# A change to a kernel

A Trainium2 kernel in Tile. Each change is traced through the code before it is run; then its result is given, and at the end why.

## The reference

~~~python
import jax, jax.numpy as jnp
from jax import lax
import numpy as np
D_MODEL = 1024
BATCH = 1
SEQ = 2048
DEPTH = 1
D_MIX = D_MODEL
HEAD_DIM = 64
ATTN_WIDTH = D_MIX // 2
ATTN_HEADS = ATTN_WIDTH // HEAD_DIM
CONV_DIM = D_MIX - ATTN_WIDTH
CONV_GROUPS = 8
CONV_K = 3
D_FF = 2816
BLOCK_Q = 128
EPS = 1e-6
N_MOD = 6
IN_SPLITS = (ATTN_WIDTH, 2 * ATTN_WIDTH, 3 * ATTN_WIDTH, 3 * ATTN_WIDTH + ATTN_HEADS,
             3 * ATTN_WIDTH + ATTN_HEADS + CONV_DIM, 3 * ATTN_WIDTH + ATTN_HEADS + 2 * CONV_DIM)
D_IN = 3 * ATTN_WIDTH + ATTN_HEADS + 3 * CONV_DIM
kernel_name = "hymba_fox_shortconv_convffn_adaln"
def rmsnorm(x, g):
    xf = x.astype(jnp.float32)
    xf = xf * lax.rsqrt(jnp.mean(xf * xf, axis=-1, keepdims=True) + EPS)
    return (xf * g.astype(jnp.float32)).astype(x.dtype)
def causal_dwconv(u, w):
    s = u.shape[1]
    up = jnp.pad(u, ((0, 0), (CONV_K - 1, 0), (0, 0)))
    y = w[0] * up[:, 0:s]
    for k in range(1, CONV_K):
        y = y + w[k] * up[:, k:k + s]
    return y
def forgetting_attention(q, k, v, logf):
    b, s, h, dh = q.shape
    fcum = jnp.cumsum(logf, axis=1)
    fcum = jnp.transpose(fcum, (0, 2, 1))
    scale = 1.0 / np.sqrt(dh)
    outs = []
    for i in range(s // BLOCK_Q):
        q0, q1 = i * BLOCK_Q, (i + 1) * BLOCK_Q
        qb = q[:, q0:q1]
        kb = k[:, :q1]
        vb = v[:, :q1]
        logits = jnp.einsum('bqhd,bkhd->bhqk', qb, kb).astype(jnp.float32) * scale
        logits = logits + fcum[:, :, q0:q1, None] - fcum[:, :, None, :q1]
        q_pos = q0 + jnp.arange(BLOCK_Q)
        k_pos = jnp.arange(q1)
        causal = k_pos[None, :] <= q_pos[:, None]
        logits = jnp.where(causal[None, None], logits, -jnp.inf)
        p = jax.nn.softmax(logits, axis=-1).astype(v.dtype)
        outs.append(jnp.einsum('bhqk,bkhd->bqhd', p, vb))
    return jnp.concatenate(outs, axis=1)
def hybrid_layer(x, c_act, w_ada, b_ada, norm1_g, w_in, b_forget, q_norm_g, k_norm_g,
                 conv_mix_w, w_out, norm2_g, w_up, ffn_conv_w, w_down):
    b, s, _ = x.shape
    mod = (c_act @ w_ada + b_ada)[:, None, :]
    sh1, sc1, g1, sh2, sc2, g2 = jnp.split(mod, N_MOD, axis=-1)
    h = rmsnorm(x, norm1_g) * (1 + sc1) + sh1
    proj = h @ w_in
    q, k, v, fg, xin, bg, cg = jnp.split(proj, IN_SPLITS, axis=-1)
    q = rmsnorm(q.reshape(b, s, ATTN_HEADS, HEAD_DIM), q_norm_g)
    k = rmsnorm(k.reshape(b, s, ATTN_HEADS, HEAD_DIM), k_norm_g)
    v = v.reshape(b, s, ATTN_HEADS, HEAD_DIM)
    logf = jax.nn.log_sigmoid((fg + b_forget).astype(jnp.float32))
    attn = forgetting_attention(q, k, v, logf).reshape(b, s, ATTN_WIDTH)
    conv = bg * causal_dwconv(cg * xin, conv_mix_w)
    mixed = jnp.concatenate([attn, conv], axis=-1)
    x = x + g1 * (mixed @ w_out)
    h2 = rmsnorm(x, norm2_g) * (1 + sc2) + sh2
    u = causal_dwconv(h2 @ w_up, ffn_conv_w)
    u_gate, u_val = jnp.split(u, 2, axis=-1)
    y = (jax.nn.silu(u_gate) * u_val) @ w_down
    return x + g2 * y
def setup_inputs(seed: int = 0) -> dict:
    key = jax.random.key(seed)
    ks = jax.random.split(key, 16)
    f32 = jnp.float32
    nrm = lambda k, shape, std: jax.random.normal(k, shape, f32) * std
    return {
        "x": nrm(ks[0], (BATCH, SEQ, D_MODEL), 1.0),
        "c": nrm(ks[1], (BATCH, D_MODEL), 1.0),
        "w_ada": nrm(ks[2], (DEPTH, D_MODEL, N_MOD * D_MODEL), 0.5 * D_MODEL ** -0.5),
        "b_ada": nrm(ks[3], (DEPTH, N_MOD * D_MODEL), 0.02),
        "norm1_g": 1.0 + nrm(ks[4], (DEPTH, D_MODEL), 0.02),
        "w_in": nrm(ks[5], (DEPTH, D_MODEL, D_IN), D_MODEL ** -0.5),
        "b_forget": jax.random.uniform(ks[6], (DEPTH, ATTN_HEADS), f32, 1.0, 4.0),
        "q_norm_g": 1.0 + nrm(ks[7], (DEPTH, HEAD_DIM), 0.02),
        "k_norm_g": 1.0 + nrm(ks[8], (DEPTH, HEAD_DIM), 0.02),
        "conv_mix_w": nrm(ks[9], (DEPTH, CONV_K, CONV_DIM), CONV_K ** -0.5),
        "w_out": nrm(ks[10], (DEPTH, D_MIX, D_MODEL), D_MIX ** -0.5),
        "norm2_g": 1.0 + nrm(ks[11], (DEPTH, D_MODEL), 0.02),
        "w_up": nrm(ks[12], (DEPTH, D_MODEL, 2 * D_FF), D_MODEL ** -0.5),
        "ffn_conv_w": nrm(ks[13], (DEPTH, CONV_K, 2 * D_FF), CONV_K ** -0.5),
        "w_down": nrm(ks[14], (DEPTH, D_FF, D_MODEL), D_FF ** -0.5),
    }
def reference(x, c, w_ada, b_ada, norm1_g, w_in, b_forget, q_norm_g, k_norm_g,
              conv_mix_w, w_out, norm2_g, w_up, ffn_conv_w, w_down):
    c_act = jax.nn.silu(c)
    for l in range(DEPTH):
        x = hybrid_layer(x, c_act, w_ada[l], b_ada[l], norm1_g[l], w_in[l], b_forget[l],
                         q_norm_g[l], k_norm_g[l], conv_mix_w[l], w_out[l], norm2_g[l],
                         w_up[l], ffn_conv_w[l], w_down[l])
    return x
_drawn_inputs = setup_inputs
def setup_inputs(seed=0):
    import zlib
    import numpy as np
    out = dict(_drawn_inputs(seed))
    spreads = {}
    factors = {'norm1_g': 6.038,
     'q_norm_g': 200.0,
     'k_norm_g': 200.0,
     'norm2_g': 63.172,
     'b_forget': 57.136}
    for name, (base, spread) in spreads.items():
        noise = np.random.default_rng([zlib.crc32(name.encode()), seed]).standard_normal(out[name].shape)
        drawn = base * np.exp(spread * noise) if base else spread * noise
        out[name] = __import__('jax').numpy.asarray(drawn.astype(out[name].dtype))
    for name, factor in factors.items():
        out[name] = (out[name] * factor).astype(out[name].dtype)
    return out
~~~

## The kernel

This version passes the check below. Parts that the changes do not touch are left out, as marked.

~~~python
from contextlib import ExitStack
from itertools import chain
import concourse.bass as bass
import concourse.tile as tile
from concourse import mybir
from concourse.masks import make_identity
from concourse._compat import with_exitstack
F32 = mybir.dt.float32
F32R = mybir.dt.float32r
F16 = mybir.dt.float16
BF16 = mybir.dt.bfloat16
I32 = mybir.dt.int32
# ... lines 13 to 17 left out
P = 128
S = 2048
D = 1024
H = 8
# ... lines 22 to 25 left out
NT = S // P
# ... lines 27 to 60 left out
):
# ... lines 62 to 76 left out
    nf_sc = dram.tile([H, S], F32, name="nf_sc")
# ... lines 78 to 106 left out
    bf_b = const.tile([P, H], F32, name="bf_b")
    fg = const.tile([P, H, NT], F32, name="fg")
# ... lines 109 to 115 left out
        yield V.tensor_scalar(b, v.bitcast(I32), 1, None, op0=ALU.logical_shift_right)
# ... lines 117 to 128 left out
    def mm3(acc, ah, al, bh, bl, first, last, pin=True):
        for a, b, st, sp in ((ah, bh, first, False), (ah, bl, False, False), (al, bh, False, last)):
            ins = T.matmul(acc, lhsT=a, rhs=b, start=st, stop=sp)
            if pin:
                K(ins)
    st = ExitStack()
    end = ctx.enter_context(ExitStack())
    with ExitStack() as ph:
        wpool = ph.enter_context(tc.tile_pool(name="wpool", bufs=8))
        ps_t = ph.enter_context(tc.tile_pool(name="ps_t", bufs=2, space=PSUM))
        ps_m = ph.enter_context(tc.tile_pool(name="ps_m", bufs=6, space=PSUM))
# ... lines 140 to 173 left out
        def weight_group(srcs, shape, tag, at_once=1):
# ... lines 175 to 179 left out
            def steps():
# ... lines 181 to 190 left out
                next(chain)
                yield
                yield
                next(chain, None)
# ... lines 195 to 209 left out
        def conv_group(j):
            return weight_group(
                [
                    w_in[hf * 512 : (hf + 1) * 512, col + j * P : col + (j + 1) * P].rearrange("(k p) n -> p k n", p=P)
                    for col in (3 * AW + H, 3 * AW + H + 2 * CD, 3 * AW + H + CD) for hf in range(2)
# ... lines 215 to 217 left out
        with ExitStack() as pa:
# ... lines 219 to 233 left out
            hf0 = [ha.tile([P, 512], F32, name=f"hf{k}") for k in range(KD)]
# ... lines 235 to 254 left out
            def modulation(j, other=()):
# ... lines 256 to 263 left out
                raw = wpool.tile([P, LINES], F32, tag="wr", name="wvr")[:, 0 : AW + H]
                rv.append(raw)
                nc.sync.dma_start(raw, w_in[j * P : (j + 1) * P, 2 * AW : 3 * AW + H])
                acc = [wap_pool.tile([P, 2 * P], F32, tag=f"mo{e}", name="acc", bufs=2) for e in range(2)]
                for k in range(KD):
                    a = acc[k % 2]
# ... lines 270 to 279 left out
                for s in range(2):
                    for e in range(2):
                        K(T.matmul(
                            pmod[:, s : s + 1], lhsT=acc[e][:, s * P : (s + 1) * P], rhs=ones[:, 0:1], start=e == 0, stop=e == 1
# ... lines 284 to 289 left out
                hi, lo = [wpool.tile([P, LINES], F32R, tag=t, name=t)[:, 0 : AW + H] for t in ("wh", "wl")]
                A.activation(hi, raw, AF.Copy)
                V.tensor_tensor(lo, raw, hi.bitcast(F32), op=ALU.subtract)
                weigh(raw, AW + H, wsum[:, j : j + 1])
# ... lines 294 to 308 left out
            def transpose_in(ch, k):
# ... lines 310 to 312 left out
                hf32 = ap.tile([P, 512], F32, tag="hf", name="hf32", bufs=2) if ch else hf0[k]
# ... lines 314 to 320 left out
            def value_products(pv, ch, t, k):
                ah, al = [h[:, t * P : (t + 1) * P] for h in ((h_hi[k][ch], h_lo[k][ch]) if ch else h0[k])]
                for n in range(2):
                    bh, bl = [w[:, n * 260 : (n + 1) * 260] for w in (wv16 if ch else wv)[k]]
                    mm3(pv[n][:, 0:260], ah, al, bh, bl, k == 0, k == KD - 1)
# ... lines 326 to 328 left out
            def first_scales():
# ... lines 330 to 338 left out
                next(chain)
                yield
                next(chain, None)
# ... lines 342 to 345 left out
                for k in range(KD):
                    t = ap.tile([P, 2 * LINES], F16, tag="wv", name="wv16", bufs=8)
                    pair = t[:, 0 : AW + H], t[:, LINES : LINES + AW + H]
# ... lines 349 to 359 left out
            for k in range(KD + 2):
                if k < KD:
                    modulation(k, () if k else normalize(0))
                if 0 < k <= KD:
                    if k == KD:
                        next(first)
# ... lines 366 to 368 left out
                if k == KD - 1:
                    load_x(1)
                    load_x(2)
                    next(first)
                if k == KD:
                    norms = normalize(1)
                    next(norms)
                if k >= 2:
                    for t in range(3):
                        value_products(early[t], 0, t, k - 2)
                        if k == KD and t == 1:
                            next(first)
            wap.__exit__(None, None, None)
            alloc_h(ph.enter_context(tc.tile_pool(name="hb", bufs=1)), (0, 1))
            next(first)
# ... lines 384 to 393 left out
            for ch in range(4):
# ... lines 395 to 398 left out
                for t in range(4):
# ... lines 400 to 404 left out
                    else:
                        pv = [ps_m.tile([P, 512], F32, tag="mm", name="pv") for _ in range(2)]
                        for k in range(KD):
                            value_products(pv, ch, t, k)
                            if (i, k) == (3, 0):
                                next(first)
# ... lines 411 to 432 left out
                    if i >= 4:
                        next(group)
                    if i >= 12:
                        next(group)
# ... lines 437 to 445 left out
        bp = ph.enter_context(tc.tile_pool(name="bp", bufs=2))
# ... lines 447 to 468 left out
        blk = bp.tile([P, H, NT], F32, tag="s_", name="blk", bufs=1)
        G.affine_select(
            out=blk, in_=ones.rearrange("p (h t) -> p h t", h=H), pattern=[[-NT, H], [0, NT]],
            compare_op=ALU.is_ge, fill=0.0, base=0, channel_multiplier=1,
        )
        G.affine_select(
            out=blk, in_=blk, pattern=[[NT, H], [1, NT]], compare_op=ALU.is_gt, fill=0.0, base=0, channel_multiplier=-1,
        )
        G.affine_select(
            out=blk, in_=blk, pattern=[[NT, H], [0, NT]], compare_op=ALU.is_ge, fill=0.0, base=NT - 1,
# ... lines 479 to 528 left out
        def value_tile(i):
            vt = bp.tile([P, AW], F32, tag="tf", name="vt")
            nc.sync.dma_start(vt, v_sc[i * P : (i + 1) * P, :])
            def split():
                vo = bp.tile([P, H, P], F16, tag="th", name="vo")
# ... lines 534 to 547 left out
        def project(w, units, col, gain, dst_hi, dst_lo, hooks, lull, group):
# ... lines 549 to 563 left out
            for i in range(NT):
                ch, t = divmod(i, 4)
                acc = ps_m.tile([P, 512], F32, tag="mm", name="acc")
                for k in range(KD):
                    ah, al = h_hi[k][ch][:, t * P : (t + 1) * P], h_lo[k][ch][:, t * P : (t + 1) * P]
                    mm3(acc, ah, al, w[k][0], w[k][1], k == 0, k == KD - 1)
# ... lines 570 to 573 left out
                next(group)
                a3 = acc.rearrange("p (h d) -> p h d", d=DH)
                sq = bp.tile([P, 512], F32, tag="z", name="sq")
                A.activation(sq, acc, AF.Square)
                r = bp.tile([P, 16], F32, tag="r", name="r")[:, 0:H]
                V.tensor_reduce(r, sq.rearrange("p (h d) -> p h d", d=DH), axis=AX.X, op=ALU.add)
                V.tensor_scalar(r, r, 1.0 / DH, units[1], op0=ALU.mult, op1=ALU.add)
                rsqrt(bp, r, H, "rq")
                qn = bp.tile([P, H, DH], F32, tag="qn", name="qn", bufs=4)
                V.tensor_tensor(qn, a3, r.unsqueeze(2).broadcast_to([P, H, DH]), op=ALU.mult)
# ... lines 584 to 601 left out
        def modulate(col, q, wms):
            acc = bp.tile([P, 256], F32, tag="mo", name="mo", bufs=2)
            for k, wm in enumerate(wms):
                if k == 0:
                    V.tensor_scalar(acc, wm, cact[:, 0:1], None, op0=ALU.mult)
                else:
                    V.scalar_tensor_tensor(acc, wm, cact[:, k : k + 1], acc, op0=ALU.mult, op1=ALU.add)
            def columns():
                pm = ps_t.tile([P, 512], F32, tag="tr", name="pm")
                for u in range(2):
                    K(T.matmul(
                        pm[:, u : u + 1], lhsT=acc[:, u * P : (u + 1) * P], rhs=ones[:, 0:1], start=True, stop=True
# ... lines 614 to 622 left out
            def rows():
                o = (0 if col == 2 * D else D) + q * 256
                pm = ps_t.tile([P, 512], F32, tag="tr", name="pm")
                K(T.matmul(pm[:, 0:256], lhsT=ones, rhs=acc, start=True, stop=True))
# ... lines 627 to 747 left out
        for j in range(4):
# ... lines 749 to 753 left out
            for ch in range(4):
# ... lines 755 to 764 left out
                for name in ("x", "c", "b"):
                    pr[name] = ps_m.tile([P, 512], F32, tag="mm", name="pr")
                    for k in range(KD):
                        wh, wl = w[name][k // 4]
                        mm3(pr[name], wh[:, k % 4, :], wl[:, k % 4, :], h_hi[k][ch], h_lo[k][ch], k == 0, k == KD - 1)
# ... lines 770 to 773 left out
                    if j < 3:
                        next(convs[j + 1][2])
                    next(wsums)
# ... lines 777 to 788 left out
                elif j == 3:
                    next(scales)
# ... lines 791 to 800 left out
    fb = end.enter_context(tc.tile_pool(name="fb", bufs=1))
# ... lines 802 to 812 left out
    order = (4, 5, 6, 7, 0, 1, 2, 3)
    wo, kept, src, wps, mp = {}, {}, {}, {}, {}
    def load_out(n):
        hf, k = n // 8, order[n % 8]
        n0 = hf * 512
        wo[k, hf] = t = fb.tile([P, 512], F32, tag=f"wo{k}{hf}", name="wo")
        K(nc.sync.dma_start(t, w_out[k * P : (k + 1) * P, n0 : n0 + 512]))
        if n == 0:
            wo["junk"] = fb.tile([P, 1024], BF16, tag="src7", name="junk")
        return (
            lambda: K(G.tensor_tensor(t, t, gates[:, n0 : n0 + 512], op=ALU.mult)),
            lambda: K(A.activation(wo["junk"][:, 0:512], t, AF.Abs, accum_out=sums[:, n : n + 1])),
        )
    def out_scales(pool):
        K(V.tensor_reduce(om[:, 0:1], vmax, axis=AX.X, op=ALU.max))
        K(V.scalar_tensor_tensor(om[:, 0:1], vi, 32768.0, om[:, 0:1], op0=ALU.mult, op1=ALU.max))
        K(V.tensor_reduce(om[:, 1:2], sums, axis=AX.X, op=ALU.max))
        yield
        gm = rim[0:2, 22:24]
        pt = pool.tile([P, 512], F32, tag="x", name="pt")
        K(T.transpose(pt[0:2, 0:P], om, ident))
        top = rim[0:2, 24:25]
        K(V.tensor_reduce(top, pt[0:2, 0:P], axis=AX.X, op=ALU.max))
        K(V.tensor_tensor(gm, ident[0:2, 0:2], top.broadcast_to([2, 2]), op=ALU.mult))
        yield
        pt = pool.tile([P, 512], F32, tag="x", name="pt")
        K(T.matmul(pt[:, 0:2], lhsT=ones[0:2, :], rhs=gm, start=True, stop=True))
        s0, s1 = pt[:, 0:2], pt[:, 2:4]
        b0, b1 = s0.bitcast(I32), s1.bitcast(I32)
        K(V.tensor_scalar(s1, s0, 2.0**-40, 2.0**60, op0=ALU.max, op1=ALU.min))
        K(V.tensor_scalar(b0, b1, 0x7F800000, None, op0=ALU.bitwise_and))
        K(V.reciprocal(s1, s0))
        K(V.tensor_scalar(b0, b1, 0x7F800000, None, op0=ALU.bitwise_and))
        K(V.tensor_scalar(osc, s0, 16384.0, None, op0=ALU.mult))
        yield
        K(V.tensor_tensor(oinv, osc[:, 0:1], osc[:, 1:2], op=ALU.mult))
        K(V.reciprocal(oinv, oinv))
        yield
    def load_mixed(Q, i):
        k, cols = order[i], slice(Q * 512, (Q + 1) * 512)
        src[Q, k] = fb.tile([P, 512], F32, tag=f"src{i}", name="src")
        K(nc.sync.dma_start(src[Q, k], m_at[k][:, cols] if k < 4 else m_cv[k - 4][:, cols]))
    def scaled_pair(tile, raw, scale):
        hi, lo = tile[:, 0:512], tile[:, 512:1024]
        K(A.activation(hi, raw, AF.Copy, scale=scale))
        K(V.scalar_tensor_tensor(lo, raw, scale, hi, op0=ALU.mult, op1=ALU.subtract))
        return hi, lo
    def prepare(Q, hf, i):
        k = order[i]
        if Q == 0:
            if (hf, i // 2) not in wps:
                wps[hf, i // 2] = fq.tile([P, 2048], F16, tag=("hi", "lo")[hf], name="wp", bufs=4)
            n0 = i % 2 * 1024
            wps["k", k, hf] = scaled_pair(wps[hf, i // 2][:, n0 : n0 + 1024], wo[k, hf], osc[:, 1:2])
        if hf == 0:
            mp[Q, k] = scaled_pair(fb.tile([P, 1024], F16, tag=f"wo{k}{Q % 2}", name="mp"), src[Q, k], osc[:, 0:1])
            if Q < 3:
                load_mixed(Q + 1, i)
    def mixed(pool):
        todo = [(Q, hf, i) for Q in range(4) for hf in range(2) for i in range(8)]
        early = pool.tile([P, 4096], F16, tag="at", name="early")
        k = order[0]
        wps["k", k, 0] = scaled_pair(early[:, 0:1024], wo[k, 0], osc[:, 1:2])
        mp[0, k] = scaled_pair(early[:, 1024:2048], src[0, k], osc[:, 0:1])
        later = [*todo[1:6], todo[0], *todo[6:]]
        ready = 0
        yield
        for n, (Q, hf, i) in enumerate(todo):
            n0, k = hf * 512, order[i]
            rows = [slice((Q * 4 + t) * P, (Q * 4 + t + 1) * P) for t in range(4)]
            while ready < min(n + (2 if n < 6 else 3 if n < 14 else 5), 64):
                prepare(*later[ready])
                ready += 1
            if hf == 0 and i == 2:
                if Q < 3:
                    kept[Q] = [wide_temp()[:, 0:D] if Q == 1 else raw_tile() for _ in range(4)]
                    for xp, r in zip(kept[Q], rows):
                        K(nc.sync.dma_start(xp, x[r, :]))
            if Q == 3 and i == 2:
                kept[3] = [fb.tile([P, 512], F32, tag=f"src{4 * hf + t}", name="x_q") for t in range(4)]
                for xp, r in zip(kept[3], rows):
# ... lines 894 to 904 stand in the diff
                    K(V.scalar_tensor_tensor(xp, acc[t], oinv, xp, op0=ALU.mult, op1=ALU.add))
                    if Q == 3:
                        G.dma_start(x1_sc[Q * 4 + t][:, n0 : n0 + 512], xp)
                    elif hf:
                        G.dma_start(x1_sc[Q * 4 + t], kept[Q][t])
            yield
    with ExitStack() as ph:
        cs = ph.enter_context(tc.tile_pool(name="cs", bufs=6))
        cp = ph.enter_context(tc.tile_pool(name="cp", bufs=2))
        ps_s = st.enter_context(tc.tile_pool(name="ps_s", bufs=4, space=PSUM, side="right"))
        ps_x = ph.enter_context(tc.tile_pool(name="ps_x", bufs=3, space=PSUM))
        ps_o = ph.enter_context(tc.tile_pool(name="ps_o", bufs=1, space=PSUM))
        def load_values(pr):
            v16 = cp.tile([P, NT, 2, P], F16, tag="v16", name="v16")
            src = v16_sc[pr].rearrange("(t p) a d -> p t a d", p=P)
            return v16, [lambda t=t: nc.sync.dma_start(v16[:, t : t + 4], src[:, t : t + 4]) for t in range(0, NT, 4)]
        v16 = []
        tile, steps = load_values(0)
        for step in steps:
            step()
        v16.append(tile)
        ring = ps_o.tile([P, 512], F32, name="po").rearrange("p (a b d) -> p a b d", b=2, d=DH)
        rings = [ring[:, a] for a in range(4)]
        chunks = []
        heads = {0: head}
        for h in range(H):
            for u in range(NT // 2):
                rows = [], []
                for p, i in enumerate((NT - 1 - u, u)):
                    w = (i + 1) * P
                    for c0 in range(0, w, 512):
                        rows[p].append((h, u, p, i, c0, min(w - c0, 512), c0 + 512 >= w))
                for n in range(4):
                    chunks += [r[n] for r in rows if n < len(r)]
        products = []
        def product(g):
            if len(products) > g:
                return
            while len(products) < min(g + GROUP, len(chunks)):
                h, u, _, i, c0, cw, last = chunks[len(products)]
                kk, qh, ql, nf = heads[h]
                qt = slice(i * P, (i + 1) * P)
                ps = ps_s.tile([P, 512], F32, tag="s", name="ps")
                K(T.matmul(ps[:, 0:cw], lhsT=qh[:, qt], rhs=kk[:, c0 : c0 + cw], start=True, stop=False))
                K(T.matmul(ps[:, 0:cw], lhsT=ql[:, qt], rhs=kk[:, c0 : c0 + cw], start=False, stop=not last))
                if last:
                    K(T.matmul(ps[:, cw - P : cw], lhsT=ident_b, rhs=maskb, start=False, stop=True))
                products.append(ps)
        taken[0] = 0
        tops = [cs.tile([P, 2, 4], F32, name=f"top{u}", bufs=1) for u in range(NT // 2)]
        for top in tops:
            G.memset(top, -3.0e38)
        def scores(un):
            nf = heads[un["h"]][3]
            un["s"] = s_t = cs.tile([P, WU], F32, tag="s", name="s_t", bufs=3)
            mx = tops[un["u"]]
            if un["u"] % 2 == 0:
                un["ll"] = cs.tile([P, 4], F32, tag="l", name="l", bufs=6)
            else:
                un["ll"] = units[-2]["ll"]
            un["l"] = un["ll"][:, 2 * (un["u"] % 2) : 2 * (un["u"] % 2) + 2]
            un["parts"] = [(NT - 1 - un["u"], NT - un["u"], 0), (un["u"], un["u"] + 1, NT - un["u"])]
            while taken[0] < len(chunks) and chunks[taken[0]][:2] == (un["h"], un["u"]):
                _, _, p, i, c0, cw, last = chunks[taken[0]]
                o0 = p * (NT - un["u"]) * P
                product(taken[0] + LEAD)
                ps = products[taken[0]]
                products[taken[0]] = None
                taken[0] += 1
                g = c0 // 512
                K(V.tensor_tensor_reduce(
                    out=s_t[:, o0 + c0 : o0 + c0 + cw], in0=ps[:, 0:cw], in1=nf[:, c0 : c0 + cw], scale=1.0,
                    scalar=-3.0e38,
                    op0=ALU.add, op1=ALU.max, accum_out=mx[:, p, g : g + 1],
                ))
                yield
            un["mx"] = cs.tile([P, 2], F32, tag="mx", name="mx")
            K(V.tensor_reduce(un["mx"], mx, axis=AX.X, op=ALU.max))
        def weights(un):
            s_t = un["s"]
# ... lines 985 to 1021 left out
                yield
        def values(un):
            near, far = un["t"]
            h = un["h"]
            rings.append(rings.pop(0))
            po2 = rings[0]
            for p, (i, n, b0) in enumerate(un["parts"]):
                po = po2[:, p, :]
                for b in range(n):
                    g = b0 + b
                    t = near[:, :, g, :] if g < WB else far[:, :, g - WB, :]
                    v = v16[h // 2][:, b, h % 2, :]
                    vh, vl = v[:, 0:DH], v[:, DH:P]
                    K(T.matmul(po, lhsT=t[:, 0, :], rhs=vh, start=b == 0, stop=False))
                    K(T.matmul(po, lhsT=t[:, 0, :], rhs=vl, start=False, stop=False))
                    K(T.matmul(po, lhsT=t[:, 1, :], rhs=vh, start=False, stop=b == n - 1))
                    if b % 4 == 3:
                        yield
            u = un["u"]
            if u < 6:
                if u != 3:
                    yield
                divide(un)
        def divide(un):
            h, u, po2 = un["h"], un["u"], rings[0]
            o = un["at"][:, NT - 1 - u : u - 1 if u else None : 2 * u + 1 - NT, (h % 2) * DH : (h % 2 + 1) * DH]
            K(V.tensor_tensor(o, po2, un["l"].unsqueeze(2).broadcast_to([P, 2, DH]), op=ALU.mult))
        def divide_early(un):
            for _ in range(4):
                yield
            if un["u"] >= 6:
                divide(un)
        def store(at, pr, chs):
            for ch in chs:
                pt = ps_x.tile([P, 512], F32, tag="x", name="pt")
                for t in range(4):
                    K(T.transpose(pt[:, t * P : (t + 1) * P], at[:, ch * 4 + t, :], ident))
                if pr < 3:
                    tm = fb.tile([P, 512], F32, tag=f"src{ch}", name="tm")
                else:
                    tm = cp.tile([P, 1024], F32, tag="wide", name="tm", bufs=3)[:, 0:512]
                K(A.activation(tm, pt, AF.Copy, scale=vi))
                nc.sync.dma_start(m_at[pr][:, ch * 512 : (ch + 1) * 512], tm)
                yield
        units = []
        gate_slots = [8 * h + u for h in range(1, 7) for u in (0, 2, 7)][:16]
        slow = []
        gated = []
        nu = NT // 2
        for s in range(H * nu + 8):
            h, u = divmod(s, nu)
            run = []
            if h < H:
                if u == 0:
                    steps = [[] for _ in range(7)]
                    if h + 1 < H:
                        heads[h + 1], steps = load_head(h + 1)
                    if h % 2 and h + 1 < H:
                        tile, v_steps = load_values(h // 2 + 1)
                        v16.append(tile)
                        for n, step in enumerate(v_steps):
                            steps[3 + n].append(step)
                    if h % 2 == 0:
                        at = cp.tile([P, NT, P], F32, tag="at", name="at")
                else:
                    for step in steps[u - 1]:
                        step()
                units.append({"h": h, "u": u, "at": at})
            for back, stage in ((1, weights), (0, scores), (4, divide_early), (3, lows), (2, turn), (4, values)):
                if 0 <= s - back < H * nu:
                    run.append(stage(units[s - back]))
            if s >= 16 and s % 16 in (0, 4):
                slow.append(store(units[s - 5]["at"], (s - 16) // 16, (0, 3) if s % 16 == 0 else (1, 2)))
            if s in gate_slots:
                gated.append(load_out(gate_slots.index(s)))
            if (H - 1) * nu <= s < H * nu - 1:
                load_mixed(0, s - (H - 1) * nu)
            if s == 54:
                slow.append(out_scales(ps_x))
            if s == H * nu - 1:
# ... lines 1102 to 1107 stand in the diff
            while run or n < 3:
                run = [g for g in run if next(g, 1) is None]
# ... lines 1110 to 1123 stand in the diff
    with ExitStack() as ph:
        fp = ph.enter_context(tc.tile_pool(name="fp", bufs=1))
        ps_u = ph.enter_context(tc.tile_pool(name="ps_u", bufs=3, space=PSUM))
        ps_n = ph.enter_context(tc.tile_pool(name="ps_n", bufs=1, space=PSUM))
        def temp():
            return fp.tile([P, 512], F32, tag="t2", name="t2", bufs=NTEMP)
        def wide_temp():
            return fp.tile([P, 1040], F32, tag="w4", name="w4", bufs=5)[:, 0:1026]
        bt = {}
        def high(raw, hi):
            K(A.activation(hi, raw, AF.Copy))
        def low(raw, hi, lo):
            K(V.tensor_tensor(lo, raw, hi, op=ALU.subtract))
        def pair(name, k):
            both = fp.tile([P, 1024], F16, tag=f"{name}{k}", name=name)
            bt[name, k] = both[:, 0:512], both[:, 512:1024]
            return bt[name, k]
        diff = lambda o, a, b: K(V.tensor_tensor(o, a, b, op=ALU.subtract))
        xn = {}
        def columns(Q, k):
            pt = ps_n.tile([P, 512], F32, tag="n", name="pt")
            for t in range(4):
                K(T.transpose(pt[:, t * P : (t + 1) * P], xn[Q][t][:, k * P : (k + 1) * P], ident))
            h = temp()
            K(A.activation(h, pt, AF.Identity, bias=sh2[:, k : k + 1], scale=a2[:, k : k + 1]))
            return h
        part = {}
        def sum_of(i, y):
            junk = fp.tile([P, D], BF16, tag="t2", name="junk", bufs=NTEMP)
            K(A.activation(junk, y, AF.Abs, accum_out=part["rim"][:, i : i + 1]))
        def operand_scales():
            rim = part["rim"]
            m, gm, top, sc, inv = rim[:, 24:26], rim[0:2, 28:30], rim[0:2, 32:33], rim[:, 36:38], rim[:, 40:41]
            sum_of(NPAIR - 1, part["y"])
            yield
            yield
            K(V.tensor_reduce(m[:, 0:1], rim[:, 0:NPAIR], axis=AX.X, op=ALU.max))
            K(V.tensor_copy(m[:, 1:2], bf_b[:, 0:1]))
            yield
            yield
            pt = ps_n.tile([P, 512], F32, tag="n", name="pt")
            K(T.transpose(pt[0:2, 0:P], m, ident))
            yield
            K(V.tensor_reduce(top, pt[0:2, 0:P], axis=AX.X, op=ALU.max))
            K(V.tensor_scalar(gm, ident[0:2, 0:2], top, None, op0=ALU.mult))
            yield
            yield
            pt = ps_n.tile([P, 512], F32, tag="n", name="pt")
            K(T.matmul(pt[:, 0:2], lhsT=ones[0:2, :], rhs=gm, start=True, stop=True))
            yield
            bits = sc.bitcast(I32)
            K(V.tensor_scalar(sc, pt[:, 0:2], 2.0**-40, 2.0**60, op0=ALU.max, op1=ALU.min))
            K(V.tensor_scalar(bits, bits, 0x7F800000, None, op0=ALU.bitwise_and))
            K(V.reciprocal(sc, sc))
            yield
            K(V.tensor_scalar(bits, bits, 0x7F800000, None, op0=ALU.bitwise_and))
            K(V.tensor_scalar(sc, sc, 4096.0, None, op0=ALU.mult))
            K(V.tensor_tensor(inv, sc[:, 0:1], sc[:, 1:2], op=ALU.mult))
            K(V.reciprocal(inv, inv))
            yield
        def norm2(Q):
            if Q == 0:
                part["rim"] = fp.tile([P, 96], F32, name="rim2")
            ss = fp.tile([P, 16], F32, tag="ss", name="ss", bufs=2)[:, 0:4]
            xn[Q] = kept[Q]
            for t in range(4):
                junk = fp.tile([P, D], BF16, tag="t2", name="junk", bufs=NTEMP)
                K(A.activation(junk, xn[Q][t], AF.Square, accum_out=ss[:, t : t + 1]))
                if t % 2:
                    yield
            K(V.tensor_scalar(ss, ss, 1.0 / D, EPS, op0=ALU.mult, op1=ALU.add))
            for ins in rsqrt_steps(fp, ss, 4, "r"):
                K(ins)
            for t in range(4):
                K(V.tensor_scalar(xn[Q][t], xn[Q][t], ss[:, t : t + 1], None, op0=ALU.mult))
                if t % 2:
                    yield
            for k in range(4):
                if Q % 2 == 0:
                    for n, name in enumerate(("b11", "b21")):
# ... lines 1204 to 1208 left out
                    continue
# ... lines 1210 to 1246 left out
        def norm2_late(Q):
# ... lines 1248 to 1309 left out
            def go_on():
                for g in list(running):
                    if next(g, 1):
# ... lines 1313 to 1333 left out
        def up_pair():
            n, j = divmod(used[0], 4)
            used[0] += 1
            return [fb.tile([P, 1024], F16, tag=f"wo{order[2 * j + e]}{n % 2}", name="pair") for e in range(2)]
# ... lines 1338 to 1388 left out
        def kept_first():
            wts = kept_weights(0)
            ready["ops"] = next(wts)
            ready["wts"] = wts
            yield
        def first_weights():
            wts = up_weights(0)
            ready["ops"] = next(wts)
            ready["wts"] = wts
            for _ in range(5):
                next(wts)
# ... lines 1400 to 1466 left out
        def up(hv):
            def product(acc, pair, name, first):
                ah, al = pair
                for k in range(4):
# ... lines 1471 to 1474 left out
                    ):
                        K(T.matmul(acc, lhsT=a, rhs=b, start=st, stop=sp, skip_group_check=True))
# ... lines 1477 to 1502 left out
            for i in range(NPAIR):
                o11, o12, os2, os4, os3, o22, os1 = ops
                flush()
                X, Y, Z = [
                    (ps_u.tile([P, 512], F32, tag="u", name="acc") if i % 2 else ps_d.tile([P, 512], F32, tag="d", name="acc"))
                    for _ in range(3)
                ]
                next(wts)
                if last:
                    next(last)
                next(wts)
# ... lines 1514 to 1518 left out
                ops = next(wts)
                p1 = temp()
                K(A.activation(p1, X, AF.Copy))
                if last:
                    next(last)
# ... lines 1524 to 1529 left out
                next(wts)
                if last:
                    next(last)
                product(X, o12, "b21", False)
                K(A.activation(gate[:, 2:514], X, AF.Copy))
                next(wts)
                next(wts)
# ... lines 1537 to 1546 left out
                next(wts)
# ... lines 1548 to 1550 left out
                next(wts)
# ... lines 1552 to 1556 left out
        def down(hv, side):
# ... lines 1558 to 1567 left out
            def banks(kinds):
                return [
                    ps_d.tile([P, 512], F32, tag="d", name="acc") if k == "d" else ps_u.tile([P, 512], F32, tag="u", name="acc")
# ... lines 1571 to 1590 left out
            def evict(p, t):
                a = acc[t]
# ... lines 1593 to 1618 left out
            for e, (p, j) in enumerate(todo):
# ... lines 1620 to 1632 left out
                if e >= 5:
                    next(operands, None)
# ... lines 1635 to 1640 left out
                if j == 0 and p in (0, 2, 3, 5):
                    acc = banks({0: "dddd", 2: "uuud", 3: "dddu", 5: "uudd"}[p])
                if j != NJ - 2:
                    for t in range(4):
                        c = slice(t * P, (t + 1) * P)
                        for jj in (j,) if j < NJ - 1 else (j - 1, j):
# ... lines 1647 to 1649 left out
                            ):
                                K(T.matmul(acc[t], lhsT=a[:, c], rhs=b, start=st, stop=sp, skip_group_check=True))
# ... lines 1652 to 1655 left out
                next(side, None)
# ... lines 1657 to 1661 left out
        for n, _ in enumerate(mix, 8):
            if n >= 17 and n % 8 != 7:
                next(early, None)
# ... lines 1665 to 1690 left out
~~~

## The check

Each version is built for the chip and then run in the instruction-level simulator with its race detector on. The run must end, and the outputs must be finite and agree with the reference within bounds. A version can fail by a data race, a semaphore race, a deadlock, NaN or inf, wrong values, a read of memory that it has not written, or a refusal by the build. The simulator fills memory that was never written with NaN and refuses most reads of bytes that still belong to an earlier tile. Tile gives a tile its slot at its first write; tiles of one tag take their slots in the order in which the code first writes them, while other ready work may be reordered; a deadlock over slots is found when the kernel is built. The race detector takes semaphore waits and drains, with what follows from them, as order. Queue order serves between TensorE's matmuls and transposes, except in the row-tile case below; on another engine it does not order a compute instruction's write after an earlier compute instruction's read, whatever the distance. It also counts as data races, when nothing orders them, two engines on one PSUM bank and 32-partition quadrant, reads included; two matmuls from different row tiles of one tiling mode into one bank and quadrant; and two Pool instructions in which different Q7 cores both read or both write the same 16 partitions, the cores being counted from each operand's start partition. A wait on an engine's compute instruction covers its earlier compute instructions. Most reads of SBUF or PSUM bytes last written under another tensor's name are refused, padding included.

## Change 1, to the kernel above

~~~diff
--- before.py
+++ after.py
@@ -894,11 +894,14 @@
                     K(nc.sync.dma_start(xp, x[r, n0 : n0 + 512]))
             if i == 0:
                 acc = [ps_d.tile([P, 512], F32, tag="d", name="acc") for _ in range(4)]
-            if i != 6:
-                for t in range(4):
-                    for e in (i,) if i < 7 else (6, 7):
-                        a, b = [m[:, t * P : (t + 1) * P] for m in mp[Q, order[e]]]
-                        mm3(acc[t], a, b, *wps["k", order[e], hf], e == 0, e == 7)
+            if i == 6:
+                continue
+            for t in range(4):
+                if i == 7 and t == 2:
+                    yield
+                for e in (i,) if i < 7 else (6, 7):
+                    a, b = [m[:, t * P : (t + 1) * P] for m in mp[Q, order[e]]]
+                    mm3(acc[t], a, b, *wps["k", order[e], hf], e == 0, e == 7)
             if i == 7:
                 for t in range(4):
                     xp = kept[Q][t][:, n0 : n0 + 512] if Q < 3 else kept[Q][t]
@@ -1102,6 +1105,7 @@
                 mix = mixed(cp)
             if s == H * nu:
                 st.close()
+                load_mixed(0, 7)
                 fq = end.enter_context(tc.tile_pool(name="fq", bufs=2, side="right"))
                 ps_d = end.enter_context(tc.tile_pool(name="ps_d", bufs=4, space=PSUM, side="right"))
             n = 0
@@ -1110,14 +1114,12 @@
                 n += 1
                 if n == 3:
                     slow = [g for g in slow if next(g, 1) is None]
+                    if s >= H * nu - 1:
+                        next(mix)
             if s - 2 in gate_slots:
                 gated[gate_slots.index(s - 2)][0]()
             if s - 4 in gate_slots:
                 gated[gate_slots.index(s - 4)][1]()
-            if s == H * nu:
-                load_mixed(0, 7)
-            if s >= H * nu - 1:
-                next(mix)
         for g in slow:
             for _ in g:
                 pass
~~~

### Trace

1. Hunks in the diff's order.
 - Hunk 1, `mixed`: `i == 6` now ends in `continue`. At `i == 7` a `yield` stands between t = 1 and t = 2. It touches the four `ps_d` banks in `acc`, the operands `mp` and `wps`, and the rhythm of the generator.
 - Hunk 2: `load_mixed(0, 7)` goes to the top of trip s == 64, after `st.close()` and before `fq` and `ps_d` open. It touches tag `src7` in `fb`, and the DRAM tensor `m_at[3]`, columns 0:512.
 - Hunk 3: `next(mix)` goes into the `while` loop at n == 3, after the `slow` step, and the old `load_mixed(0, 7)` and `next(mix)` at the end of the trip are removed.

2. Hunk 1, number of yields. Before, each (Q, hf) gave eight yields, one per i. After, i = 0..5 give six, i = 6 gives none, and i = 7 gives one in the middle and one at the end, which is again eight. With the first yield after `early`, the total stays 1 + 64 = 65. The `s` loop runs to 71, so it takes nine of them (s = 63..71) and `enumerate(mix, 8)` gets the other 56. The count is unchanged.

3. Hunk 1, operands at i = 7. Does the bare `continue` skip a preparation? `while ready < min(n + ..., 64): prepare(*later[ready])` stands above it and runs for n = 6 too: n = 5 leaves ready at 7, n = 6 takes it to 9, n = 7 to 10. `later[6]` and `later[7]` are i = 6 and i = 7, so both pairs exist before the first product that reads them. The start and stop flags are still `e == 0` and `e == 7`: e = 0 opens the group, and e = 6 and 7 go together for each t.

4. Hunk 1, banks across the new yield. `acc` is four whole-bank tiles of `ps_d`, bufs=4. Between t = 1 and t = 2 other generators issue TensorE work into their own tiles. The eviction `scalar_tensor_tensor(xp, acc[t], oinv, ...)` still follows t = 3 in code. TensorE matmuls start and complete in program order, as the Trainium skill says of the tensor engine, and VectorE's read of `acc[t]` is a dependency that Tile tracks. `hi` and `lo` of `mp[Q, 3]` are not re-tagged inside the trip. This place holds.

5. Hunk 3, first call. `mix = mixed(cp)` is made at s = 63 before the `while`. The loop `while run or n < 3` reaches n = 3 exactly once, so there is one call per trip. At s = 63 the call reads `wo[4, 0]`, `src[0, 4]` and `osc`. `out_scales` is appended at s = 54 and steps at s = 54, 55, 56, 57, and `osc` is written in its third step, s = 56. `load_mixed(0, 0)` ran at s = 56. All written in time.

6. Hunk 3, `ps_d` and `fq`. The call at s = 64 runs n = 0, i = 0, which allocates `fq` tiles in `prepare` and `acc` in `ps_d`. Both names are assigned at the top of trip 64, before the `while`. Is `ps_s` still used after `st.close()`? The last `scores` unit is 63, at s = 63, so no product is issued later. The pools are in order.

7. Hunk 2, the SBUF side. Tag `src7` was held by `wo["junk"]`, [P, 1024] BF16, 2048 bytes, the size of [P, 512] F32. The gate slots are 8, 10, 15, 16, 18, 23, 24, 26, 31, 32, 34, 39, 40, 42, 47, 48, so the last use of junk is at s = 52. The earlier load finds the slot free of later junk accesses.

8. Hunk 2, the DRAM side. `order[7]` is 3, so `load_mixed(0, 7)` issues `nc.sync.dma_start(src[0, 3], m_at[3][:, 0:512])`. Question: who writes `m_at[3][:, 0:512]` before that? The printed writer is `store`: `nc.sync.dma_start(m_at[pr][:, ch * 512 : (ch + 1) * 512], tm)`. With pr = 3 it is made by `slow.append(store(units[s - 5]["at"], (s - 16) // 16, ...))`: (64 - 16) // 16 = 3 only at s = 64 (chunks 0, 3) and s = 68 (chunks 1, 2). Earlier, s = 48 and 52 give pr = 2, and s = 16..36 give 0 and 1. So columns 0:512 of `m_at[3]` are written by the trip-64 generator alone.

9. When does that generator run? `store` is a generator and appending runs none of its body. Its first `next` is `slow = [g for g in slow if next(g, 1) is None]` at n == 3 inside the `while` of s = 64, and that step does ch = 0. In the version before, `load_mixed(0, 7)` stood after this loop, at the end of trip 64, so the read came after the write in code. Now it stands before the `while`, in the same trip, so the read comes first.

10. Can Tile restore the order? Tile derives dependencies from the access history in code order. With the read first, the later store becomes a write after a read: the store waits for the load. No edge makes the load wait for the store. The Trainium skill's DMA page says that a DMA which reads what an earlier one wrote needs that one's completion semaphore; here the writer is not even earlier. The load therefore gets bytes that the kernel has not written.

11. Could the bytes be valid for another reason? The definition of `m_at` is left out. The other printed readers and writers of index 3 are only these. The simulator fills unwritten memory with NaN, so no stale correct value stands there. Does a later load replace `src[0, 3]`? `load_mixed(Q + 1, i)` writes `src[1, 3]`, after `mp[0, 3]` has been made from the bad tile. Nothing repairs it.

12. Consequence if the read itself were let through: at n = 6 (s = 70) `scaled_pair` makes `mp[0, 3]` from NaN, and the products at e = 7 spread it over the first 512 rows of x1. That would be the NaN outcome, but it comes after the read.

13. Ranking. Hunks 1 and 3 hold. The moved load is wrong on every schedule, since code order fixes read before write. The forecast is that the version fails first as a read of DRAM that was never written; a report of NaN is the nearest alternative, and a race is less likely because Tile still orders the two accesses, only the wrong way round.

Verdict before the run: it reads memory that it has not written, or goes out of bounds (chance of passing: 3 in 100).

### Result

The version produced NaN or inf.

~~~text
NonfiniteError: m_at3_74 has 65536 nan elements, 100%
~~~

## Trying a fix

Steps 8 and 9 found this fault. The name `m_at3_74` fits `m_at[3]`, and 65536 = 128 × 512 is its columns 0:512, all NaN. The load must follow the `ch = 0` step of `store` in code, so it goes directly after the `slow` step.

~~~diff
--- before.py
+++ after.py
@@ -1106,5 +1106,4 @@
             if s == H * nu:
                 st.close()
-                load_mixed(0, 7)
                 fq = end.enter_context(tc.tile_pool(name="fq", bufs=2, side="right"))
                 ps_d = end.enter_context(tc.tile_pool(name="ps_d", bufs=4, space=PSUM, side="right"))
@@ -1115,4 +1114,6 @@
                 if n == 3:
                     slow = [g for g in slow if next(g, 1) is None]
+                    if s == H * nu:
+                        load_mixed(0, 7)
                     if s >= H * nu - 1:
                         next(mix)
~~~

The `slow` step in trip 64 traces the store of chunk 0, so the load that follows depends on it. `src[0, 3]` is first needed in trip 70, and the later load of columns 512:1024 follows the chunk 1 store of trip 68. No tile or yield is added. The earlier `next(mix)` inside the `while` could still expose a slot or ordering fault in left-out lines such as `raw_tile`, but none shows in the printed code. Chance of passing: 88 in 100.

The patched version passed the check.

The run confirms that tracing the load behind the `ch = 0` store is enough; it tests hunks 1 and 3 only together, and the patched version was not run on a chip. The patch cures the fault. It gives up the load's place ahead of the `while`, yet the load still stands earlier than at the end of trip 64, and hunks 1 and 3 stay whole.

## Why change 1 failed

Tile takes dependencies from the access history in code order, a rule of the framework, so a load traced before the store that fills its bytes never waits for it. Before the change, the end-of-trip place of `load_mixed(0, 7)`, behind the whole `while`, protected these lines.

A chip would meet the same fault (not run): the load would fetch whatever DRAM held into `src[0, 3]`, and `mp[0, 3]` would carry it into the first 512 rows.

The trace in hindsight. The cause was right, the predicted kind of failure was not: the check reported NaN. Steps 8 to 10 decided it, and they hold.

Step 13 is false in "fails first as a read of DRAM that was never written": the message is a `NonfiniteError`. Step 12 is false in "That would be the NaN outcome, but it comes after the read": the tensor named is the DRAM source itself, not `mp[0, 3]` or x1.

The result bears out step 11: nothing else had filled that slice, though the definition of `m_at` is left out. The patched version keeps the hunk 1 changes and `next(mix)` in the loop and passes, which supports steps 2 to 6.

To carry over. When a load of a DRAM scratch tensor is moved earlier, find the trip and the `next` that actually runs the generator storing those columns; appending it writes nothing, and Tile keeps the order that the code gives to two accesses of the same bytes when at least one of them is a write.
